# A change to a kernel

A Trainium2 kernel in raw Bass for eight cores. Each change is traced through the code before it is run; then its result is given, and at the end why.

## The inputs

From the reference program:

~~~python
D_MODEL = 2048
BATCH = 2
SEQ = 8192
DEPTH = 1
DEC_BATCH = 128
DEC_SEQ = 4
PAST_LEN = 16384
PAGE_SIZE = 128
HEAD_DIM = 64
N_HEADS = D_MODEL // (2 * HEAD_DIM)
N_KV_HEADS = 4
GROUP = N_HEADS // N_KV_HEADS
ATT_W = N_HEADS * HEAD_DIM
KV_W = N_KV_HEADS * HEAD_DIM
WINDOW = 128
BLOCK = WINDOW
D_CONV = D_MODEL // 2
CONV_W = 31
N_BRANCH = 2
D_FF = 4 * D_MODEL
IN_W = ATT_W + 2 * KV_W + 2 * D_CONV + N_BRANCH * D_MODEL
EPS = 1e-6
NEG = -1e30
ATTN_SCALE = HEAD_DIM ** -0.5
kernel_name = "hybrid_swa_sink_conformer_gated_decode_step"
def setup_inputs(seed: int = 0) -> dict:
    key = jax.random.key(seed)
    ks = jax.random.split(key, 24)
    f32 = jnp.float32
    def nrm(k, shape, scale):
        return jax.random.normal(k, shape, f32) * scale
    return {
        "x_prompt": nrm(ks[0], (BATCH, SEQ, D_MODEL), 1.0),
        "x_sample": nrm(ks[1], (DEC_BATCH, DEC_SEQ, D_MODEL), 1.0),
        "cache_k": nrm(ks[2], (DEPTH, DEC_BATCH, WINDOW, N_KV_HEADS, HEAD_DIM), 1.0),
        "cache_v": nrm(ks[3], (DEPTH, DEC_BATCH, WINDOW, N_KV_HEADS, HEAD_DIM), 1.0),
        "state_conv": nrm(ks[4], (DEPTH, DEC_BATCH, CONV_W - 1, D_CONV), 0.5),
        "norm1_g": 1.0 + nrm(ks[5], (DEPTH, D_MODEL), 0.02),
        "w_in": nrm(ks[6], (DEPTH, D_MODEL, IN_W), D_MODEL ** -0.5),
        "b_gate": nrm(ks[7], (DEPTH, N_BRANCH * D_MODEL), 0.01),
        "sink": nrm(ks[8], (DEPTH, N_HEADS), 0.5),
        "w_attn_o": nrm(ks[9], (DEPTH, ATT_W, D_MODEL), ATT_W ** -0.5),
        "conv_w": nrm(ks[10], (DEPTH, CONV_W, D_CONV), CONV_W ** -0.5),
        "conv_b": nrm(ks[11], (DEPTH, D_CONV), 0.01),
        "cln_g": 1.0 + nrm(ks[12], (DEPTH, D_CONV), 0.02),
        "cln_b": nrm(ks[13], (DEPTH, D_CONV), 0.01),
        "w_conv_o": nrm(ks[14], (DEPTH, D_CONV, D_MODEL), D_CONV ** -0.5),
        "w_out": nrm(ks[15], (DEPTH, D_MODEL, D_MODEL), D_MODEL ** -0.5),
        "norm2_g": 1.0 + nrm(ks[16], (DEPTH, D_MODEL), 0.02),
        "w_up": nrm(ks[17], (DEPTH, D_MODEL, D_FF), D_MODEL ** -0.5),
        "w_down": nrm(ks[18], (DEPTH, D_FF, D_MODEL), D_FF ** -0.5),
        "norm_f_g": 1.0 + nrm(ks[19], (D_MODEL,), 0.02),
    }
~~~

## The kernel

This version passes the check below. Parts that the changes do not touch are left out, as marked.

~~~python
import numpy as np
from contextlib import ExitStack
from dataclasses import dataclass
import concourse.bass as bass
import concourse.mybir as mybir
from concourse.bass_utils import run_bass_kernel_spmd
F32 = mybir.dt.float32
BF16 = mybir.dt.bfloat16
AF = mybir.ActivationFunctionType
ALU = mybir.AluOpType
AX = mybir.AxisListType
D = 2048
DFF = 8192
EPS = 1e-6
NEG = 1e30
SCALE = 0.125
NCORES = 8
NTOK = 2112
GROUPS = [dict(nb=5, b0=0, halo=128, samp=0), dict(nb=6, b0=5, halo=0, samp=0), dict(nb=5, b0=11, halo=0, samp=64)]
TMAX = 768
V_G1, V_G2, V_GF, V_BG, V_CB, V_LG, V_LB, V_SK, V_SS, V_N = 0, 16, 32, 48, 80, 88, 96, 104, 120, 121
class Done:
    def __init__(self, sem, step=1):
        self.sem, self.step, self.n, self.at = sem, step, 0, {}
    def out(self, *key):
        self.n += self.step
        self.at[key] = self.n
        return self.sem, self.step
    def of(self, *key):
        return self, self.at.get(key, 0)
    def all(self):
        return self, self.n
class Counting:
    def wait_ge(self, sem, v):
        return self
    def then_inc(self, sem, v):
        return self
    def matmul(self, **k):
        return self
    def transpose(self, **k):
        return self
    def activation(self, **k):
        return self
    def copy(self, **k):
        return self
    def memset(self, **k):
        return self
    def tensor_copy(self, **k):
        return self
    def tensor_tensor(self, **k):
        return self
    def tensor_scalar(self, **k):
        return self
    def scalar_tensor_tensor(self, **k):
        return self
    def tensor_reduce(self, **k):
        return self
    def copy_predicated(self, **k):
        return self
    def reciprocal(self, **k):
        return self
    def dma_start(self, **k):
        return self
class Engine:
    def __init__(self, e):
        self.e, self.seen = e, {}
    def wait_ge(self, done, v):
        if self.seen.get(id(done), 0) < v:
            self.seen[id(done)] = v
            self.e.wait_ge(done.sem, v)
# ... lines 71 to 89 left out
def build():
    nc = bass.Bass("TRN2", target_bir_lowering=False)
    es = ExitStack()
    with es:
        def din(name, shape, dt=F32):
            return nc.dram_tensor(name, list(shape), dt, kind="ExternalInput").ap()
        def dout(name, shape, dt=F32):
            return nc.dram_tensor(name, list(shape), dt, kind="ExternalOutput").ap()
        xm = din("xm", [16, 128, 128 + NTOK])
# ... lines 99 to 117 left out
        uscr = nc.dram_tensor("uscr", [3, 8, 128, 800], BF16, kind="Internal").ap()
        sscr = nc.dram_tensor("sscr", [8, 128, 560], BF16, kind="Internal").ap()
        def sb(name, shape, dt):
            return es.enter_context(nc.sbuf_tensor(name, list(shape), dt))
        N_ = sb("N", [128, 16 * TMAX], BF16)
        R2 = sb("R2", [128, 16 * TMAX], F32)
        MIX = sb("MIX", [128, 12800], BF16)
        GT = sb("GT", [128, 6400], F32)
        wsl = [sb(f"w{i}", [128, 16, 512], BF16) for i in range(3)]
        TMP = sb("TMP", [128, 2304], F32)
        AT = sb("AT", [128, 4128], BF16)
# ... lines 129 to 139 left out
        RS = sb("RS", [128, TMAX], F32)
# ... lines 141 to 145 left out
        ps = [es.enter_context(nc.psum_tensor(f"ps{i}", [128, 512], F32)) for i in range(8)]
        psb = [p[:, :].bitcast(BF16) for p in ps]
        def done(name, step=1):
            return Done(es.enter_context(nc.semaphore(name)), step)
        MM, AC, VE, PO = done("pe_sums"), done("act_tiles"), done("dve_tiles"), done("pool_tiles")
# ... lines 151 to 154 left out
        L_us = [done(f"stored_u{i}", 16) for i in range(2)]
        L_ss = [done(f"stored_s{i}", 16) for i in range(2)]
        L_ub, L_kc, L_vc, L_vs8 = done("land_ub", 16), done("land_kc", 16), done("land_vc", 16), done("land_vs8", 16)
        L_wd = [done(f"land_wd{i}", 16) for i in range(8)]
        L_X = [done(f"land_X{i}", 16) for i in range(4)]
        L_xr = [done(f"land_xr{i}", 16) for i in range(8)]
        L_y = [done(f"stored_y{i}", 16) for i in range(8)]
        L_o = [done(f"stored_o{i}", 16) for i in range(5)]
        nf = N_[:, :]
# ... lines 164 to 171 left out
        PT = AT[:, 2080:2080 + 2048]
# ... lines 173 to 185 left out
        def mk(g):
            G = Grp()
# ... lines 188 to 209 left out
            def view(nk, c):
                nonlocal o
                v = r2b[:, o:o + nk * c].rearrange("p (k c) -> p k c", c=c)
                o += nk * c
                return v
            G.vt = view(G.nb + 1 + (1 if G.SA else 0), 256)
            G.kT = view(2, G.KW)
            G.uT = view(8, G.UW)
            if G.SA:
                G.ub = view(8, 560).rearrange("p k (r b) -> p k r b", b=16)
                G.qS0 = None
            o = max(o, 16 * G.NM)
            G.qT = view(8, G.NM)
            G.sT = view(8, G.NM)
            assert o <= 32 * TMAX, o
            G.h = r2f[:, 0:16 * G.NM].rearrange("p (k c) -> p k c", c=G.NM)
            G.c = r2f[:, 0:8 * G.NM].rearrange("p (k c) -> p k c", c=G.NM)
            G.mix = mxb[:, 0:16 * G.NM].rearrange("p (k c) -> p k c", c=G.NM)
# ... lines 228 to 257 left out
            G.S, G.R = tf[:, 0:G.NM], tf[:, 768:768 + G.NM]
            return G
        Gs = [mk(g) for g in range(len(GROUPS))]
        slabs = []
        for G in Gs:
            slabs += ([2, 3] if G.HL else [3, 2]) + [0, 1, 5, 4, 6] + list(range(7, 23))
            ups = [[23 + 4 * fb + sl for sl in range(4)] for fb in range(4)]
# ... lines 265 to 272 left out
        def put(kind, G=None, **k):
            it = It(kind, G, **k)
            plan.append(it)
            return it
        def take(r, by, *key):
            at[r] = (at.get(r, -1) + 1) % len(rings[r])
            b = rings[r][at[r]]
            old = held.get(b)
            held[b] = (by, key)
            return b, old
        def slab():
            here[0] += 1
            put("slab", i=here[0])
        def dense(kind, G, by, *key, **k):
            b, free = take("d", by, *key)
            it = put(kind, G, i=here[0], b=b, free=free, **k)
            slab_last[here[0]] = (kind, G.g, it.a, it.m, it.c)
            return it
        nst = [0]
        acc = {}
        def stat(it, which):
            key = (it.G.g, which, it.c)
            it.free2 = acc.get(key)
            if it.free2 is None:
                acc[key] = (AC, ("sq0",) + key)
            else:
                it.n = nst[0]
                nst[0] += 1
                acc[key] = (PO, ("acc", it.n))
            G = it.G
            G.summed[which, it.c] = acc[key]
        nring = [0]
        def run(main, side=None, per=1.0):
            credit = 0.0
            for _ in main:
                credit += per
                while side is not None and credit >= 1.0:
                    credit -= 1.0
                    if next(side, "end") == "end":
                        side = None
            return side
        def drain(g):
            if g is not None:
                for _ in g:
                    pass
        def norm_first(G):
            put("xs_load", G)
            for x in range(2):
                b, free = take("d", AC, "rs", G.g, x)
                put("xs_sq", G, c=x, b=b, free=free)
                put("rstd1", G, c=x, b=b)
                for k in range(16):
                    put("xs_row", G, c=x, m=k)
# ... lines 326 to 339 left out
        def norm_apply(G):
            put("xa", G, m=0, a=1)
            put("xa", G, m=1, a=1)
            yield
            for k in range(16):
                put("xa_row", G, m=k)
                if k + 2 < 16:
                    put("xa", G, m=k + 2, a=1)
                yield
        def ua_stage(G, hf):
            slab()
            for m in range(4):
                for c in range(2):
                    dense("ua", G, AC, "ua", G.g, hf, m, c, a=hf, m=m, c=c)
                    yield
        def ub_stage(G, hf):
            slab()
            if hf == 0:
                put("ub0", G)
            for m in range(4):
                for c in range(2):
                    dense("ub", G, AC, "tu", G.g, hf, m, c, a=hf, m=m, c=c, n=nring[0])
                    nring[0] += 1
                    yield
            put("us", G, a=hf)
# ... lines 365 to 378 left out
        def q_stage(G, hf):
            slab()
            for m in range(4):
                for c in range(2):
                    dense("q", G, VE, "q", G.g, hf, m, c, a=hf, m=m, c=c)
                    yield
# ... lines 385 to 423 left out
        def att_stage(G):
# ... lines 425 to 434 left out
            G.units = units
            for k in range(n + 3):
                x = units[k] if k < n else None
                if 0 <= k - 3 < n:
                    y = units[k - 3]
                    if y[0] == "p":
                        flag = k % 2 == 1
                        b, free = take("O", AC if flag else VE, "ya", G.g, y[2], y[1])
                        put("att_v", G, m=k - 3, u=y, b=b, free=free, flag=flag)
                    else:
                        b, free = take("O", VE, "ya", G.g, 0, "s", y[1])
                        put("smp_v", G, m=k - 3, u=y, b=b, free=free)
                if x and x[0] == "p":
                    b, free = take("S", AC, "cs", G.g, k, 0)
                    b2, free2 = take("S", AC, "cs", G.g, k, 1)
                    fresh = k < 2 or units[k - 1][0] == "s" or units[k - 2][0] == "s" or units[k - 2][2] != x[2]
                    put("att_s1", G, m=k, u=x, b=b, free=free, b2=b2, free2=free2, flag=fresh)
                elif x:
                    b, free = take("S", VE, "sa", G.g, k, 0)
                    b2, free2 = take("S", VE, "sa", G.g, k, 1)
                    put("smp_s", G, m=k, u=x, b=b, free=free, b2=b2, free2=free2)
                if 0 <= k - 2 < n:
                    put("att_n" if units[k - 2][0] == "p" else "smp_n", G, m=k - 2, u=units[k - 2])
                if x is None or x[0] == "p":
                    yield
                if x and x[0] == "p":
                    b, free = take("S", VE, "cp", G.g, k, 0)
                    b2, free2 = take("S", VE, "cp", G.g, k, 1)
                    put("att_s0", G, m=k, u=x, b=b, free=free, b2=b2, free2=free2)
                if 0 <= k - 2 < n:
                    y = units[k - 2]
                    if y[0] == "p":
# ... lines 467 to 475 left out
                yield
        def gate_stage(G, cb, which):
            slab()
            for m in range(4):
                for c in range(2):
                    dense("gate", G, AC, "gate", G.g, which, cb, m, c, a=cb * 2 + which, m=m, c=c)
                    yield
        def mix_stage(G, cb, side=None):
            slab()
            if cb == 0:
                for m in range(4):
                    for c in range(2):
                        dense("ao", G, VE, "ao", G.g, cb, m, c, a=cb, m=m, c=c)
                        yield
                drain(side)
                for c in range(2):
                    for m in range(4):
                        dense("co", G, VE, "co", G.g, cb, m, c, a=cb, m=m, c=c)
                        yield
            else:
                for m in range(4):
                    for c in range(2):
                        dense("ao", G, VE, "ao", G.g, cb, m, c, a=cb, m=m, c=c)
                        dense("co", G, VE, "co", G.g, cb, m, c, a=cb, m=m, c=c)
                        yield
        def fin_stat(G, c, which):
            b, free = take("d", AC, "root", G.g, which, c)
            put("root", G, a=which, c=c, b=b, free=free)
        def out_stage(G):
            for m in range(8):
                put("xr", G, m=m)
            for cb in range(4):
                slab()
                for mm_ in range(4):
                    m = cb * 4 + mm_
                    for c in range(2):
                        stat(dense("out", G, VE, "h", G.g, m, c, m=m, c=c), 0)
                        yield
                    if m + 8 < 16:
                        put("xr", G, m=m + 8)
        def up_stage(G, fb):
            cnt = 0
            for sl in range(4):
                slab()
                for m in range(4):
                    for c in range(2):
                        it = dense("up", G, VE, "rl", G.g, fb, sl * 4 + m, c, a=fb, m=sl * 4 + m, c=c)
                        cnt += 1
                        if fb == 0 and cnt <= 2:
                            fin_stat(G, cnt - 1, 0)
                        put("up_out", G, a=fb, m=sl * 4 + m, c=c, b=it.b, n=nring[0])
                        nring[0] += 1
                        yield
        def dn_stage(G, fb):
            for cb in range(4):
                slab()
                order = [(mm_, c) for mm_ in range(4) for c in range(2)]
                tail = fb == 3 and cb == 3 and G.last
                if tail:
                    order = [(mm_, c) for c in range(2) for mm_ in range(4)]
                for mm_, c in order:
                    it = dense("dn", G, VE, "hd", G.g, fb, cb * 4 + mm_, c, a=fb, m=cb * 4 + mm_, c=c)
                    if fb == 3:
                        stat(it, 1)
                    if tail and c == 1:
                        if mm_ == 1:
                            fin_stat(G, 0, 1)
                        elif mm_ == 2:
                            fin_rows(G, 0, 0, 4)
                        elif mm_ == 3:
                            fin_rows(G, 0, 4, 16)
                    yield
        ny = [0]
        def store(G, m, k, c):
            put("y", G, m=m, a=k, c=c, i=ny[0])
            ny[0] += 1
        def fin_rows(G, c, m0, m1):
            for m in range(m0, m1):
                put("fin1", G, m=m, c=c)
                if m % 4 == 3 and (m < 12 or c == 0):
                    store(G, m - 3, 4, c)
                elif m > 11 and m % 2 == 1 and c == 1:
                    store(G, m - 1, 2, c)
        def fin_stage(G):
            for c in range(2):
                fin_stat(G, c, 1)
            yield
            for m in range(16):
                put("fin", G, m=m)
                if m % 2 == 1:
                    store(G, m - 1, 2, -1)
                yield
# ... lines 568 to 570 left out
        for G in Gs:
# ... lines 572 to 590 left out
            rings["d"] = list(range(8))
            for cb in range(1, 4):
                run(gate_stage(G, cb, 0))
                run(gate_stage(G, cb, 1))
                run(mix_stage(G, cb))
            run(out_stage(G))
            nxt_ = None if G.last else Gs[G.g + 1]
            run(up_stage(G, 0))
            run(up_stage(G, 1))
# ... lines 600 to 615 left out
            def freed(free):
                if free:
                    pe.wait_ge(*free[0].of(*free[1]))
            def landed(it):
                pe.wait_ge(*L_w[it.i % 3].of("slab", it.i))
            def normed(G, kc, lo, n):
                for x, (l0, w) in enumerate(G.th):
                    if l0 < lo + n and lo < l0 + w:
                        pe.wait_ge(*VE.of("nT", G.g, kc, x))
            def from_n(it, out, lo, n, m):
                G, w = it.G, wsl[it.i % 3]
                freed(it.free)
                landed(it)
                for kc in range(16):
                    normed(G, kc, lo, n)
                    ins = e.matmul(out=out, lhsT=w[:, kc, m * 128:(m + 1) * 128], rhs=G.nT[:, kc, lo:lo + n],
                                   start=(kc == 0), stop=(kc == 15))
                ins.then_inc(*MM.out(it.kind, G.g, it.a, it.m, it.c))
# ... lines 634 to 819 left out
        def scalar(e):
            act = Engine(e)
            act.wait_ge(*L_vec.of("vec"))
            for it in plan:
# ... lines 824 to 848 left out
                    e.activation(out=G.uat[:, it.m, c0 - G.ulo:c0 - G.ulo + n], in_=ps[it.b][:, 0:n], func=AF.Copy,
                                 scale=0.5).then_inc(*AC.out("ua", G.g, it.a, it.m, it.c))
                elif kind == "ub0" and not G.HL:
                    act.wait_ge(*AC.of("cu", G.g - 1))
                    e.copy(out=G.uT[:, :, 0:32], in_=cuT[:, :, :]).then_inc(*AC.out("u0", G.g))
                elif kind == "ub":
                    c0, n = G.uc[it.c]
# ... lines 856 to 861 left out
                    e.copy(out=cuT[:, :, :], in_=G.uT[:, :, G.TP:G.TP + 32]).then_inc(*AC.out("cu", G.g))
                elif kind == "kv0":
                    if G.g:
                        for by in L_y:
                            act.wait_ge(*by.of("y", G.g - 1))
                        act.wait_ge(*AC.of("ckT", G.g - 1))
                        e.copy(out=G.kT[:, :, 0:128], in_=ckT[:, :, :]).then_inc(*AC.out("k0", G.g))
# ... lines 869 to 882 left out
                    act.wait_ge(*VE.of("v", G.g, G.nb))
                    e.copy(out=cvt[:, :], in_=G.vt[:, G.nb, :]).then_inc(*AC.out("cvt", G.g))
                elif kind == "conv_out":
                    if it.m == 0:
                        for by in L_us + (L_ss if G.SA else []):
                            act.wait_ge(*by.of(G.g))
                        if G.SA:
                            act.wait_ge(*L_vs8.of(G.g))
                    for j, (c0, n, smp) in enumerate(G.segs):
                        act.wait_ge(*MM.of("conv", G.g, it.m, j))
                        e.activation(out=G.c[:, it.m, c0:c0 + n], in_=ps[it.bs[j]][:, 0:n], func=AF.Identity,
# ... lines 894 to 909 left out
                elif kind == "ln":
                    c0, n = G.ch[it.c]
                    ch = it.m
                    act.wait_ge(*VE.of("r", G.g, ch, it.c))
                    e.activation(out=G.sT[:, ch, c0:c0 + n], in_=G.c[:, ch, c0:c0 + n], func=AF.Silu,
                                 scale=vec[:, V_LG + ch:V_LG + ch + 1],
                                 bias=vec[:, V_LB + ch:V_LB + ch + 1]).then_inc(*AC.out("s", G.g, ch, it.c))
                elif kind == "att_s1":
# ... lines 918 to 921 left out
                    for hh in range(2):
                        act.wait_ge(*MM.of("s", G.g, it.m, 1, hh))
                        e.activation(out=Sp[2 * (it.m % 2) + hh][:, :, 0:128],
                                     in_=ps[it.b2 if hh else it.b][:, :].rearrange("p (g c) -> p g c", g=4),
                                     func=AF.Copy).then_inc(*AC.out("cs", G.g, it.m, hh))
                elif kind == "att_e":
                    act.wait_ge(*VE.of("nm", G.g, it.m))
# ... lines 929 to 1009 left out
        def vector(e):
# ... lines 1011 to 1016 left out
            def norm_row(G, k, x, row):
                lo, n = G.th[x]
                ve.wait_ge(*VE.of("rr", G.g, x))
                e.scalar_tensor_tensor(out=G.nT[:, k, lo:lo + n], in0=row, scalar=vec[:, V_G1 + k:V_G1 + k + 1],
                                       in1=RS[:, lo:lo + n], op0=ALU.mult,
                                       op1=ALU.mult).then_inc(*VE.out("nT", G.g, k, x))
            for it in plan:
                G, kind = it.G, it.kind
                if kind == "const":
                    e.tensor_scalar(out=hbg[:, :], in0=vec[:, V_BG:V_BG + 32], scalar1=0.5, scalar2=None,
                                    op0=ALU.mult).then_inc(*VE.out("cst1"))
                    e.tensor_scalar(out=nsk[:, :], in0=vec[:, V_SK:V_SK + 17], scalar1=-1.0, scalar2=None,
                                    op0=ALU.mult).then_inc(*VE.out("cst"))
                elif kind == "rstd1":
                    lo, n = G.th[it.c]
                    ve.wait_ge(*AC.of("rs", G.g, it.c))
                    e.reciprocal(out=RS[:, lo:lo + n], in_=RS[:, lo:lo + n]).then_inc(*VE.out("rr", G.g, it.c))
                elif kind == "xs_row":
                    ve.wait_ge(*L_xs[it.c][it.m // 4].of("xs"))
# ... lines 1036 to 1041 left out
                elif kind == "ub":
                    c0, n = G.uc[it.c]
                    ch = it.a * 4 + it.m
                    ve.wait_ge(*AC.of("tu", G.g, it.a, it.m, it.c))
                    rg = ring[it.n % 2]
                    t0 = min(c0 + n, G.HL + G.TP)
                    if G.SA and it.c == 1:
                        for out, a0, a1 in ((G.ub[:, ch, 31:35, :].rearrange("p r b -> p (r b)"), t0, G.T),
                                            (ut[:, ch, :], G.T - 96, G.T)):
                            e.scalar_tensor_tensor(out=out, in0=rg[:, a0 - c0:a1 - c0], scalar=1.0,
                                                   in1=G.uat[:, it.m, a0 - G.ulo:a1 - G.ulo], op0=ALU.add,
                                                   op1=ALU.mult).then_inc(*VE.out("ux", ch, a0))
                    e.scalar_tensor_tensor(out=G.uT[:, ch, c0 - G.HL + 32:t0 - G.HL + 32], in0=rg[:, 0:t0 - c0], scalar=1.0,
                                           in1=G.uat[:, it.m, c0 - G.ulo:t0 - G.ulo], op0=ALU.add,
                                           op1=ALU.mult).then_inc(*VE.out("ring", it.n))
                    VE.at["u", G.g, it.a, it.m, it.c] = VE.n
                elif kind == "kv0" and G.g:
                    for by in L_y:
                        ve.wait_ge(*by.of("y", G.g - 1))
                elif kind == "v":
                    t0, w = it.u
# ... lines 1063 to 1066 left out
                    e.tensor_copy(out=G.vt[0:w, it.m, :], in_=ps[it.b][0:w, 0:256]).then_inc(*VE.out("v", G.g, it.m))
                elif kind == "q":
                    c0, n = G.ch[it.c]
                    ve.wait_ge(*MM.of("q", G.g, it.a, it.m, it.c))
                    e.tensor_scalar(out=G.qT[:, it.a * 4 + it.m, c0:c0 + n], in0=ps[it.b][:, 0:n], scalar1=-SCALE,
                                    scalar2=None, op0=ALU.mult).then_inc(*VE.out("q", G.g, it.a, it.m, it.c))
                elif kind == "csum" and it.m:
                    ve.wait_ge(*AC.of("c", G.g, it.m, len(G.segs) - 1))
# ... lines 1075 to 1078 left out
                elif kind == "ln_stat":
                    c0, n = G.ch[it.c]
                    q = tf[:, 1536 + 384 * it.c:1536 + 384 * it.c + n]
                    M, R = G.S1[:, c0:c0 + n], G.S2[:, c0:c0 + n]
                    ve.wait_ge(*AC.of("lnM", G.g, it.c))
                    e.tensor_tensor(out=q, in0=M, in1=M, op=ALU.mult).then_inc(*VE.out("lnq", G.g, it.c))
                    ve.wait_ge(*VE.of("lnq", G.g, it.c))
                    ve.wait_ge(*MM.of("lnV", G.g, 1))
# ... lines 1087 to 1174 left out
                elif kind == "ao":
# ... lines 1176 to 1179 left out
                    e.scalar_tensor_tensor(out=tA, in0=tA, scalar=1.0, in1=ps[it.b][:, 0:n], op0=ALU.add,
                                           op1=ALU.mult).then_inc(*VE.out("ao", G.g, it.a, it.m, it.c))
                elif kind == "co":
                    c0, n = G.ch[it.c]
# ... lines 1184 to 1186 left out
                    e.scalar_tensor_tensor(out=gB, in0=gB, scalar=1.0, in1=ps[it.b][:, 0:n], op0=ALU.add,
                                           op1=ALU.mult).then_inc(*VE.out("co", G.g, it.a, it.m, it.c))
                    ve.wait_ge(*VE.of("ao", G.g, it.a, it.m, it.c))
                    ve.wait_ge(*VE.of("co", G.g, it.a, it.m, it.c))
                    e.tensor_tensor(out=G.mix[:, it.a * 4 + it.m, c0:c0 + n], in0=gB, in1=G.tA[:, it.m, c0:c0 + n],
                                    op=ALU.add).then_inc(*VE.out("mix", G.g, it.a, it.m, it.c))
                elif kind == "out":
                    c0, n = G.ch[it.c]
                    ve.wait_ge(*MM.of("out", G.g, 0, it.m, it.c))
                    ve.wait_ge(*L_xr[it.m % 8].of(G.g, it.m))
                    e.scalar_tensor_tensor(out=G.h[:, it.m, c0:c0 + n], in0=ps[it.b][:, 0:n], scalar=0.5,
                                           in1=G.xr[it.m % 8][:, c0:c0 + n], op0=ALU.mult,
                                           op1=ALU.add).then_inc(*VE.out("h", G.g, it.m, it.c))
                elif kind == "up_out":
                    c0, n = G.ch[it.c]
# ... lines 1202 to 1205 left out
                    e.scalar_tensor_tensor(out=ring[it.n % 2][:, 0:n], in0=ps[it.b][:, 0:n], scalar=0.0,
                                           in1=G.R[:, c0:c0 + n], op0=ALU.max,
                                           op1=ALU.mult).then_inc(*VE.out("rl", G.g, it.a, it.m, it.c))
                elif kind == "dn":
                    c0, n = G.ch[it.c]
# ... lines 1211 to 1233 left out
        def gpsimd(e):
            po = Engine(e)
            def load(j):
                if j >= 3:
                    po.wait_ge(*MM.of(*slab_last[j - 3]))
                e.dma_start(out=wsl[j % 3][:, :, :], in_=w_all[slabs[j]]).then_inc(*L_w[j % 3].out("slab", j))
            for it in plan:
                G, kind = it.G, it.kind
                if kind == "xs_load":
                    po.wait_ge(*L_xs[0][2].of("xs"))
                    load(0)
                    po.wait_ge(*L_xs[1][3].of("xs"))
                    po.wait_ge(*L_w[0].of("slab", 0))
                    load(1)
                elif kind == "slab":
                    if it.i == 0:
                        po.wait_ge(*L_w[1].of("slab", 1))
                    if it.i + 2 < len(slabs):
                        load(it.i + 2)
# ... lines 1253 to 1256 left out
                elif kind == "xa_sq" and it.m:
                    po.wait_ge(*AC.of("xsq", G.g, it.m))
                    po.wait_ge(*PO.of("xadd", G.g, it.m - 1))
                    e.tensor_tensor(out=RS[:, 0:G.T], in0=RS[:, 0:G.T], in1=G.row[it.m % 2],
                                    op=ALU.add).then_inc(*PO.out("xadd", G.g, it.m))
                elif kind == "ub0" and G.SA:
                    for by in L_y:
                        po.wait_ge(*by.of("y", G.g - 1))
                    e.dma_start(out=G.ub[:, :, 0:31, :], in_=stf[:, :, :, :]).then_inc(*L_ub.out(G.g))
                elif kind == "kc":
                    po.wait_ge(*MM.of("dn", G.g - 1, 2, 15, 1))
                    e.dma_start(out=G.Kc, in_=kcf[:, :, :, :]).then_inc(*L_kc.out(G.g))
                    e.dma_start(out=G.vca, in_=cv[0:6].rearrange("b w c -> w b c")).then_inc(*L_vc.out(G.g))
                    e.dma_start(out=G.vcb, in_=cv[6:16].rearrange("b w c -> w b c")).then_inc(*L_vc.out(G.g))
                elif kind == "wd":
                    wi = it.m % G.nwd
                    if it.m >= G.nwd:
                        po.wait_ge(*MM.of("conv", G.g, it.m - G.nwd, len(G.segs) - 1))
                    elif wi < 2 and G.g:
                        po.wait_ge(*MM.of("conv", G.g - 1, 7, len(Gs[G.g - 1].segs) - 1))
                    elif G.g:
                        po.wait_ge(*MM.of("dn", G.g - 1, 3, 15, 1))
                    else:
                        po.wait_ge(*VE.of("nT", 0, 15, 1))
                    e.dma_start(out=G.wd[wi][:, :, :], in_=wdx[it.m]).then_inc(*L_wd[wi].out(G.g, it.m))
                elif kind == "csum" and it.m:
                    po.wait_ge(*AC.of("cq", G.g, it.m))
                    if it.m > 1:
                        po.wait_ge(*PO.of("s2", G.g, it.m - 1))
                    e.tensor_tensor(out=G.S2, in0=G.S2, in1=G.cq, op=ALU.add).then_inc(*PO.out("s2", G.g, it.m))
                elif kind == "ln_e" and it.n % 2 == 0:
# ... lines 1288 to 1309 left out
                elif (kind == "out" or kind == "dn" and it.a == 3) and it.free2:
                    c0, n = G.ch[it.c]
                    q = 1536 + 384 * (it.n % 2)
                    S = G.S[:, c0:c0 + n]
# ... lines 1314 to 1316 left out
        def sync(e):
            sp = Engine(e)
            e.dma_start(out=vec[:, :], in_=vecs[:, :]).then_inc(*L_vec.out("vec"))
            for it in plan:
# ... lines 1321 to 1360 left out
                elif kind == "X":
# ... lines 1362 to 1366 left out
                    else:
                        sp.wait_ge(*VE.of("nT", 0, 15, 1))
                    sp.wait_ge(*L_us[ch // 4].of(G.g))
                    if G.SA:
                        sp.wait_ge(*L_ss[ch // 4].of(G.g))
                    for tap in range(4):
                        e.dma_start(out=G.X[i][32 * tap:32 * tap + 32, :, :],
# ... lines 1374 to 1379 left out
                elif kind == "vs8":
                    vn = G.vt[:, G.nb + 1, :]
                    sp.wait_ge(*VE.of("vs8", G.g))
                    sp.wait_ge(*VE.of("v", G.g, G.nb + 1))
                    for t in range(4):
                        for bb in range(2):
                            e.dma_start(out=vs8[t * 2 + bb:t * 2 + bb + 1, :, :],
                                        in_=vn[t * 16 + bb:t * 16 + bb + 15:2, :]).then_inc(*L_vs8.out(G.g))
                elif kind == "xr":
                    m = it.m
                    if m < 8:
                        sp.wait_ge(*VE.of("mix", G.g, 3, min(3, (3072 * (m % 4 + 1) - 1) // (4 * G.NM)) if m < 4 else 3, 1))
                    else:
                        sp.wait_ge(*VE.of("h", G.g, m - 8, 1))
                    e.dma_start(out=G.xr[m % 8], in_=xm[m, :, 128 + G.off:128 + G.off + G.NM]).then_inc(*L_xr[m % 8].out(G.g, m))
                elif kind == "cache":
                    if G.g == 0:
                        e.dma_start(out=ksn[:, :, :], in_=ck[:, 4:128, :]).then_inc(*L_o[4].out("kc"))
# ... lines 1398 to 1400 left out
                elif kind == "y":
                    m, k, j = it.m, it.a, it.i % 8
                    c0, n = (0, G.NM) if it.c < 0 else G.ch[it.c]
                    sp.wait_ge(*VE.of("fin", G.g, m + k - 1, max(it.c, 0) if it.c >= 0 else 1))
                    sp.wait_ge(*L_y[j].all())
                    e.dma_start(out=yT[m:m + k, :, G.off + c0:G.off + c0 + n].rearrange("k p c -> p k c"),
                                in_=G.h[:, m:m + k, c0:c0 + n]).then_inc(*L_y[j].out("y", G.g))
            for by in [L_vec, L_msk, L_ub, L_kc, L_vc, L_vs8] + L_w + L_us + L_ss + L_wd + L_X + L_xr + L_xa + L_o + L_y:
                sp.wait_ge(*by.all())
        for G in Gs:
            def quad(x, j, bufs=(mxf, gtf)):
                o = (x * 2 + j % 2) * 1536
                return bufs[j // 2][:, o:o + 1536]
            G.quad = quad
        assert Gs[0].T == 768
        for G in Gs:
            G.ya_by = {}
        for it in plan:
# ... lines 1419 to 1424 left out
        for by in every:
# ... lines 1426 to 1428 left out
            def _(e):
                tensor(e)
            @block.scalar
            def _(e):
                scalar(e)
            @block.vector
            def _(e):
                vector(e)
            @block.gpsimd
            def _(e):
                gpsimd(e)
            @block.sync
            def _(e):
                sync(e)
# ... lines 1443 to 1487 left out
    for cb in range(4):
# ... lines 1489 to 1504 left out
        xm = np.ascontiguousarray(np.concatenate([xpc, xsc], axis=0).T.reshape(16, 128, 128 + NTOK))
# ... lines 1506 to 1545 left out
~~~

## The check

Each version is built for the chip and then run in the instruction-level simulator with its race detector on. The run must end, and the outputs must be finite and agree with the reference within bounds. A version can fail by a data race, a semaphore race, a deadlock, NaN or inf, wrong values, a read of memory that it has not written, or a refusal by the build. The simulator fills memory that was never written with NaN and refuses most reads of bytes that still belong to an earlier tile.

## Change 1, to the kernel above

~~~diff
--- before.py
+++ after.py
@@ -214,13 +214,17 @@
                 return v
             G.vt = view(G.nb + 1 + (1 if G.SA else 0), 256)
             G.kT = view(2, G.KW)
+            G.o_kv = (0, o)
             G.uT = view(8, G.UW)
+            G.o_u = (G.o_kv[1], o)
             if G.SA:
                 G.ub = view(8, 560).rearrange("p k (r b) -> p k r b", b=16)
-                G.qS0 = None
+            G.o_ub = (G.o_u[1], o)
             o = max(o, 16 * G.NM)
             G.qT = view(8, G.NM)
+            G.o_q = (o - 8 * G.NM, o)
             G.sT = view(8, G.NM)
+            G.o_s = (o - 8 * G.NM, o)
             assert o <= 32 * TMAX, o
             G.h = r2f[:, 0:16 * G.NM].rearrange("p (k c) -> p k c", c=G.NM)
             G.c = r2f[:, 0:8 * G.NM].rearrange("p (k c) -> p k c", c=G.NM)
@@ -258,6 +262,11 @@
             G.S, G.R = tf[:, 0:G.NM], tf[:, 768:768 + G.NM]
             return G
         Gs = [mk(g) for g in range(len(GROUPS))]
+        def stores_over(G, span):
+            if G.g == 0:
+                return []
+            two = 4 * Gs[G.g - 1].NM
+            return [L_y[j] for j in range(8) if span[0] < two * (j + 1) and two * j < span[1]]
         slabs = []
         for G in Gs:
             slabs += ([2, 3] if G.HL else [3, 2]) + [0, 1, 5, 4, 6] + list(range(7, 23))
@@ -435,6 +444,23 @@
             G.units = units
             for k in range(n + 3):
                 x = units[k] if k < n else None
+                if 0 <= k - 2 < n:
+                    put("att_n" if units[k - 2][0] == "p" else "smp_n", G, m=k - 2, u=units[k - 2])
+                if x and x[0] == "p":
+                    b, free = take("S", AC, "cs", G.g, k, 0)
+                    b2, free2 = take("S", AC, "cs", G.g, k, 1)
+                    fresh = k < 2 or units[k - 1][0] == "s" or units[k - 2][0] == "s" or units[k - 2][2] != x[2]
+                    put("att_s1", G, m=k, u=x, b=b, free=free, b2=b2, free2=free2, flag=fresh)
+                elif x:
+                    b, free = take("S", VE, "sa", G.g, k, 0)
+                    b2, free2 = take("S", VE, "sa", G.g, k, 1)
+                    put("smp_s", G, m=k, u=x, b=b, free=free, b2=b2, free2=free2)
+                if x is None or x[0] == "p":
+                    yield
+                if x and x[0] == "p":
+                    b, free = take("S", VE, "cp", G.g, k, 0)
+                    b2, free2 = take("S", VE, "cp", G.g, k, 1)
+                    put("att_s0", G, m=k, u=x, b=b, free=free, b2=b2, free2=free2)
                 if 0 <= k - 3 < n:
                     y = units[k - 3]
                     if y[0] == "p":
@@ -444,23 +470,6 @@
                     else:
                         b, free = take("O", VE, "ya", G.g, 0, "s", y[1])
                         put("smp_v", G, m=k - 3, u=y, b=b, free=free)
-                if x and x[0] == "p":
-                    b, free = take("S", AC, "cs", G.g, k, 0)
-                    b2, free2 = take("S", AC, "cs", G.g, k, 1)
-                    fresh = k < 2 or units[k - 1][0] == "s" or units[k - 2][0] == "s" or units[k - 2][2] != x[2]
-                    put("att_s1", G, m=k, u=x, b=b, free=free, b2=b2, free2=free2, flag=fresh)
-                elif x:
-                    b, free = take("S", VE, "sa", G.g, k, 0)
-                    b2, free2 = take("S", VE, "sa", G.g, k, 1)
-                    put("smp_s", G, m=k, u=x, b=b, free=free, b2=b2, free2=free2)
-                if 0 <= k - 2 < n:
-                    put("att_n" if units[k - 2][0] == "p" else "smp_n", G, m=k - 2, u=units[k - 2])
-                if x is None or x[0] == "p":
-                    yield
-                if x and x[0] == "p":
-                    b, free = take("S", VE, "cp", G.g, k, 0)
-                    b2, free2 = take("S", VE, "cp", G.g, k, 1)
-                    put("att_s0", G, m=k, u=x, b=b, free=free, b2=b2, free2=free2)
                 if 0 <= k - 2 < n:
                     y = units[k - 2]
                     if y[0] == "p":
@@ -502,7 +511,7 @@
             b, free = take("d", AC, "root", G.g, which, c)
             put("root", G, a=which, c=c, b=b, free=free)
         def out_stage(G):
-            for m in range(8):
+            for m in range(8, 16):
                 put("xr", G, m=m)
             for cb in range(4):
                 slab()
@@ -511,20 +520,23 @@
                     for c in range(2):
                         stat(dense("out", G, VE, "h", G.g, m, c, m=m, c=c), 0)
                         yield
-                    if m + 8 < 16:
-                        put("xr", G, m=m + 8)
         def up_stage(G, fb):
+            late = []
             cnt = 0
             for sl in range(4):
                 slab()
                 for m in range(4):
                     for c in range(2):
                         it = dense("up", G, VE, "rl", G.g, fb, sl * 4 + m, c, a=fb, m=sl * 4 + m, c=c)
+                        late.append((sl * 4 + m, c, it.b))
                         cnt += 1
-                        if fb == 0 and cnt <= 2:
-                            fin_stat(G, cnt - 1, 0)
-                        put("up_out", G, a=fb, m=sl * 4 + m, c=c, b=it.b, n=nring[0])
-                        nring[0] += 1
+                        if fb == 0 and cnt in (3, 4):
+                            fin_stat(G, cnt - 3, 0)
+                        if fb or cnt >= 4:
+                            for m_, c_, b_ in late:
+                                put("up_out", G, a=fb, m=m_, c=c_, b=b_, n=nring[0])
+                                nring[0] += 1
+                            late = []
                         yield
         def dn_stage(G, fb):
             for cb in range(4):
@@ -591,8 +603,12 @@
             rings["d"] = list(range(8))
             for cb in range(1, 4):
                 run(gate_stage(G, cb, 0))
+                put("xr", G, m=3 * cb - 3)
                 run(gate_stage(G, cb, 1))
+                put("xr", G, m=3 * cb - 2)
                 run(mix_stage(G, cb))
+                if cb < 3:
+                    put("xr", G, m=3 * cb - 1)
             run(out_stage(G))
             nxt_ = None if G.last else Gs[G.g + 1]
             run(up_stage(G, 0))
@@ -849,6 +865,8 @@
                     e.activation(out=G.uat[:, it.m, c0 - G.ulo:c0 - G.ulo + n], in_=ps[it.b][:, 0:n], func=AF.Copy,
                                  scale=0.5).then_inc(*AC.out("ua", G.g, it.a, it.m, it.c))
                 elif kind == "ub0" and not G.HL:
+                    for by in stores_over(G, G.o_u):
+                        act.wait_ge(*by.of("y", G.g - 1))
                     act.wait_ge(*AC.of("cu", G.g - 1))
                     e.copy(out=G.uT[:, :, 0:32], in_=cuT[:, :, :]).then_inc(*AC.out("u0", G.g))
                 elif kind == "ub":
@@ -862,7 +880,7 @@
                     e.copy(out=cuT[:, :, :], in_=G.uT[:, :, G.TP:G.TP + 32]).then_inc(*AC.out("cu", G.g))
                 elif kind == "kv0":
                     if G.g:
-                        for by in L_y:
+                        for by in stores_over(G, G.o_kv):
                             act.wait_ge(*by.of("y", G.g - 1))
                         act.wait_ge(*AC.of("ckT", G.g - 1))
                         e.copy(out=G.kT[:, :, 0:128], in_=ckT[:, :, :]).then_inc(*AC.out("k0", G.g))
@@ -883,11 +901,14 @@
                     act.wait_ge(*VE.of("v", G.g, G.nb))
                     e.copy(out=cvt[:, :], in_=G.vt[:, G.nb, :]).then_inc(*AC.out("cvt", G.g))
                 elif kind == "conv_out":
-                    if it.m == 0:
-                        for by in L_us + (L_ss if G.SA else []):
-                            act.wait_ge(*by.of(G.g))
-                        if G.SA:
-                            act.wait_ge(*L_vs8.of(G.g))
+                    lo, hi = 2 * it.m * G.NM, 2 * (it.m + 1) * G.NM
+                    for x in range(2):
+                        if lo < G.o_u[0] + (x + 1) * 4 * G.UW and G.o_u[0] + x * 4 * G.UW < hi:
+                            act.wait_ge(*L_us[x].of(G.g))
+                        if G.SA and hi > G.o_ub[0]:
+                            act.wait_ge(*L_ss[x].of(G.g))
+                    if G.SA:
+                        act.wait_ge(*L_vs8.of(G.g))
                     for j, (c0, n, smp) in enumerate(G.segs):
                         act.wait_ge(*MM.of("conv", G.g, it.m, j))
                         e.activation(out=G.c[:, it.m, c0:c0 + n], in_=ps[it.bs[j]][:, 0:n], func=AF.Identity,
@@ -910,6 +931,8 @@
                 elif kind == "ln":
                     c0, n = G.ch[it.c]
                     ch = it.m
+                    for by in stores_over(G, G.o_s):
+                        act.wait_ge(*by.of("y", G.g - 1))
                     act.wait_ge(*VE.of("r", G.g, ch, it.c))
                     e.activation(out=G.sT[:, ch, c0:c0 + n], in_=G.c[:, ch, c0:c0 + n], func=AF.Silu,
                                  scale=vec[:, V_LG + ch:V_LG + ch + 1],
@@ -1042,6 +1065,8 @@
                 elif kind == "ub":
                     c0, n = G.uc[it.c]
                     ch = it.a * 4 + it.m
+                    for by in stores_over(G, (G.o_u[0], G.o_ub[1])):
+                        ve.wait_ge(*by.of("y", G.g - 1))
                     ve.wait_ge(*AC.of("tu", G.g, it.a, it.m, it.c))
                     rg = ring[it.n % 2]
                     t0 = min(c0 + n, G.HL + G.TP)
@@ -1055,8 +1080,8 @@
                                            in1=G.uat[:, it.m, c0 - G.ulo:t0 - G.ulo], op0=ALU.add,
                                            op1=ALU.mult).then_inc(*VE.out("ring", it.n))
                     VE.at["u", G.g, it.a, it.m, it.c] = VE.n
-                elif kind == "kv0" and G.g:
-                    for by in L_y:
+                elif kind == "kv0":
+                    for by in stores_over(G, G.o_kv):
                         ve.wait_ge(*by.of("y", G.g - 1))
                 elif kind == "v":
                     t0, w = it.u
@@ -1067,6 +1092,8 @@
                     e.tensor_copy(out=G.vt[0:w, it.m, :], in_=ps[it.b][0:w, 0:256]).then_inc(*VE.out("v", G.g, it.m))
                 elif kind == "q":
                     c0, n = G.ch[it.c]
+                    for by in stores_over(G, G.o_q):
+                        ve.wait_ge(*by.of("y", G.g - 1))
                     ve.wait_ge(*MM.of("q", G.g, it.a, it.m, it.c))
                     e.tensor_scalar(out=G.qT[:, it.a * 4 + it.m, c0:c0 + n], in0=ps[it.b][:, 0:n], scalar1=-SCALE,
                                     scalar2=None, op0=ALU.mult).then_inc(*VE.out("q", G.g, it.a, it.m, it.c))
@@ -1195,7 +1222,7 @@
                     ve.wait_ge(*MM.of("out", G.g, 0, it.m, it.c))
                     ve.wait_ge(*L_xr[it.m % 8].of(G.g, it.m))
                     e.scalar_tensor_tensor(out=G.h[:, it.m, c0:c0 + n], in0=ps[it.b][:, 0:n], scalar=0.5,
-                                           in1=G.xr[it.m % 8][:, c0:c0 + n], op0=ALU.mult,
+                                           in1=(G.h[:, it.m, :] if it.m < 8 else G.xr[it.m - 8])[:, c0:c0 + n], op0=ALU.mult,
                                            op1=ALU.add).then_inc(*VE.out("h", G.g, it.m, it.c))
                 elif kind == "up_out":
                     c0, n = G.ch[it.c]
@@ -1260,10 +1287,12 @@
                     e.tensor_tensor(out=RS[:, 0:G.T], in0=RS[:, 0:G.T], in1=G.row[it.m % 2],
                                     op=ALU.add).then_inc(*PO.out("xadd", G.g, it.m))
                 elif kind == "ub0" and G.SA:
-                    for by in L_y:
+                    for by in stores_over(G, G.o_ub):
                         po.wait_ge(*by.of("y", G.g - 1))
                     e.dma_start(out=G.ub[:, :, 0:31, :], in_=stf[:, :, :, :]).then_inc(*L_ub.out(G.g))
                 elif kind == "kc":
+                    for by in stores_over(G, G.o_s):
+                        po.wait_ge(*by.of("y", G.g - 1))
                     po.wait_ge(*MM.of("dn", G.g - 1, 2, 15, 1))
                     e.dma_start(out=G.Kc, in_=kcf[:, :, :, :]).then_inc(*L_kc.out(G.g))
                     e.dma_start(out=G.vca, in_=cv[0:6].rearrange("b w c -> w b c")).then_inc(*L_vc.out(G.g))
@@ -1388,10 +1417,12 @@
                 elif kind == "xr":
                     m = it.m
                     if m < 8:
-                        sp.wait_ge(*VE.of("mix", G.g, 3, min(3, (3072 * (m % 4 + 1) - 1) // (4 * G.NM)) if m < 4 else 3, 1))
+                        sp.wait_ge(*AC.of("s", G.g, 7, 1))
                     else:
-                        sp.wait_ge(*VE.of("h", G.g, m - 8, 1))
-                    e.dma_start(out=G.xr[m % 8], in_=xm[m, :, 128 + G.off:128 + G.off + G.NM]).then_inc(*L_xr[m % 8].out(G.g, m))
+                        i = m - 8
+                        sp.wait_ge(*VE.of("mix", G.g, 3, min(3, (3072 * (i + 1) - 1) // (4 * G.NM)) if i < 4 else 3, 1))
+                    e.dma_start(out=G.h[:, m, :] if m < 8 else G.xr[m - 8],
+                                in_=xm[m, :, 128 + G.off:128 + G.off + G.NM]).then_inc(*L_xr[m % 8].out(G.g, m))
                 elif kind == "cache":
                     if G.g == 0:
                         e.dma_start(out=ksn[:, :, :], in_=ck[:, 4:128, :]).then_inc(*L_o[4].out("kc"))
~~~

### Trace

1. Hunks in order.
   - `mk`: records spans `o_kv`, `o_u`, `o_ub`, `o_q`, `o_s` in bf16 elements of R2 and drops `G.qS0`.
   - `stores_over`: picks those of the 8 `L_y` whose earlier stores overlap a span.
   - `att_stage`: `att_n`/`smp_n` move ahead of the score items, `att_v`/`smp_v` move behind `att_s0`.
   - `out_stage`: puts xr 8..15 at its start; xr 0..7 go to the gate and mix loop.
   - `up_stage`: the first up_outs are deferred and `root` comes at counts 3 and 4.
   - ACT, VE and Pool: whole-`L_y` waits become `stores_over` waits at ub0, kv0, ub, ln, q and kc.
   - `conv_out`: waits go per row.
   - VE `out`: in1 is `G.h` for rows under 8.
   - sync `xr`: rows 0..7 land in `G.h`, rows 8..15 in `G.xr[m - 8]`, both on `L_xr[m % 8]`.

2. Spans. Group 1: nb=6, NM=768. vt is 7*256=1792. With a key width of 896, kT takes 1792, reaching 3584. uT with 800 columns takes 6400, reaching 9984. `max(o, 16*768=12288)`, so qT is 12288..18432 and sT 18432..24576, equal to `32 * TMAX`. `o_q` is read right after qT's view and `o_s` after sT's, each subtracting 8*NM, so both name their own view. The left-out lines give KW and UW, but the recorded spans follow `o` itself.

3. Does `stores_over` pick the right stores? A non-last group puts 8 stores in `fin_stage`, two rows each, `i` from a multiple of 8. So `L_y[j]` of group g-1 stores rows 2j and 2j+1, which in bf16 units start at 2j*2*NM = 4*NM*j. `two = 4 * NM` of the previous group matches. For group 1, prior NM=640, two=2560, and `o_kv`=(0,3584) gives j=0,1. The last group's different stores are never looked up. Each y store is preceded by `sp.wait_ge(*L_y[j].all())`, so the values are cumulative and safe. Group 0 gets an empty list.

4. Are the writers covered once the whole waits go? uT: ACT ub0 and VE ub wait. kT and vt: kv0 waits on both ACT and VE. qT: VE q. sT: ACT ln. ub: the Pool load, and VE's writes through (`o_u[0]`, `o_ub[1]`). Kc's position is left out; its load gained the wait over `o_s`, and that it lies there cannot be read here.

5. `conv_out` per row. Row m of `G.c` covers 2*m*NM..2*(m+1)*NM. Group 1, uT halves 3584..6784 and 6784..9984: row 0 (0..1536) waits on neither, row 2 (3072..4608) on half 0, row 4 (6144..7680) on both, row 7 (10752..12288) on none. By row 7 both were met earlier in the same queue. With samples, rows reaching past `o_ub[0]` wait on both `L_ss`, and `L_vs8` is waited by all. The removed m==0 waits reappear where bytes overlap.

6. Attention order. `take` calls on ring S keep their sequence (cs 0, cs 1, cp 0, cp 1), and ring O keeps one take per k. `att_n` for k-2 now precedes `att_s1` for k, which overwrites `Sp[2 * (it.m % 2) + hh]` of the same parity. `att_v` for k-3 still follows the `att_e` of k-3, put two trips before. The waits themselves are partly left out (lines 918 to 921, 467 to 475). No printed wait points to a later plan item.

7. `up_stage`, fb=0. Dense 1..3, then root c=0 takes a bank, dense 4, root c=1 takes one: 6 of the 8 banks in ring d. Then four up_outs flush in order, and from then on each flushes at once. Roots are before the up_outs that read `G.R`. No bank needed by a held item is asked for before the flush, and fb≥1 flushes every time.

8. Data side of xr 0..7. `G.h[:, m, :]` for m<8 is byte for byte `G.c[:, m, :]`, both from `r2f` with NM columns. The load waits `AC.of("s", G.g, 7, 1)`, the last ln row, whose activation reads `G.c`. Everything older in that span had already been overwritten by c; row 7 ends at 16*NM, at or below qT's start. VE `out` reads and writes the same fp32 span elementwise, which is an ordinary in-place operand. No writer collides.

9. Semaphore side of xr. The key is `L_xr[m % 8].out(G.g, m)`. In group 0, `L_xr[0]` gets 16 for m=0 and 32 for m=8. Before, xr 8 waited `VE.of("h", G.g, 0, 1)`, and that VE item had waited `L_xr[0].of(G.g, 0)`, so the first load had arrived before the second was issued. That wait is gone. Now xr 8 waits only `VE.of("mix", G.g, 3, ..., 1)`.

10. mix depends on ao, co and gate results; the printed items for these do not name `L_xr`. The sole printed waiter on `L_xr` is VE `out`, and that comes after mix in VE's queue. Between xr 0 and xr 8, sync waits on AC "s" and VE "mix" only, in the printed lines. So nothing orders the arrival of load 0 before the issue of load 8.

11. Can sharing a queue close it? The Trainium skill's DMA page says completion is not FIFO per issuing engine, and that two DMAs in flight on one semaphore let `sem ≥ 16·(k+1)` pass early, since each of the 16 engines posts its own +1. VE's `ve.wait_ge(*L_xr[it.m % 8].of(G.g, it.m))` for m=0 asks for 16; engines finishing both loads can supply counts from load 8 while an engine of load 0 is still outstanding. That wait can thus be met by different increments. The same holds for m=1..7 with 9..15, in each group.

12. Does a distance in time remove it? xr 0 is put after the first gate slab of cb=1, long before out. xr 7 is put after the second gate slab of cb=3 and xr 15 at `out_stage`, one mix stage apart. So arrival first is very likely in practice, and values would likely be right, yet the order is only by time. `y` guards against just this with `L_y[j].all()`; xr has no such line.

13. Across groups: group 1's xr 0 waits AC "s" of group 1, which lies behind group 0's out items on VE that waited for 32. That boundary is ordered.

14. Weighing. Space, spans, conv rows, attention order and the in-place add hold up on the printed lines. The fault met first is the shared `L_xr[m % 8]`: a wait for 16 while a second DMA can also increment. It arises on structure in every group, so a race detector should report a semaphore race, ahead of a data race on `G.h`. The doubt left is whether the detector credits in-order completion on one queue, or a left-out sync line waits in between.

Verdict before the run: it fails with a semaphore race (chance of passing: 23 in 100).

### Result

The version failed with a semaphore race.

~~~text
SemaphoreRace: DVE (I-30018) waits for semaphore $139 land_xr0 >= 16, which can be met by SP (I-35099) (incremented it to 16) and also by SP (I-35108) (incremented it to 32): on hardware the wait may pass after either.
~~~

## Trying a fix

Steps 9 to 11 found it: DVE's wait for `land_xr0` >= 16 is row 0's, I-35099 is load 0 and I-35108 load 8. The sync queue must see load i land before issuing load i + 8; waiting there covers all eight semaphores and every group.

~~~diff
--- before.py
+++ after.py
@@ -1421,4 +1421,5 @@
                     else:
                         i = m - 8
+                        sp.wait_ge(*L_xr[i].of(G.g, i))
                         sp.wait_ge(*VE.of("mix", G.g, 3, min(3, (3072 * (i + 1) - 1) // (4 * G.NM)) if i < 4 else 3, 1))
                     e.dma_start(out=G.h[:, m, :] if m < 8 else G.xr[m - 8],
~~~

Load i + 8 is now issued after the increments counted by the wait for load i, so its increments cannot meet that wait. Load i is always earlier in the plan and needs nothing from load i + 8, so no deadlock should arise; counts and space stay unchanged. The main risk is a second, hidden fault: group 1's conv_out rows reach 12288, past its `o_u` end at 9984, so the narrowed store waits may leave a gap unless left-out waits order it. Chance of passing: 70 in 100.

The patched version passed the check.

The run confirms that the added wait removes the reported race, and no second fault showed; the patched version was not run on a chip. The patch cures the fault. It gives up the overlap of load i with load i + 8 and holds the sync items behind that wait. "The sync queue must see load i land" is too strong: a separate semaphore for each of the 16 rows in `L_xr` would also serve.

## Why change 1 failed

The message and the Trainium skill's page on DMA both point to the deciding rule: a wait counts increments, not loads, so it is safe only if an uncounted increment is ordered after the wait or after those it counts. Before the change, `VE.of("h", G.g, m - 8, 1)` gave that order.

A chip could be harmed: VE could read part of `G.h` before row 0 lands, though the long gap makes it unlikely (not run).

The trace in hindsight. The forecast was right, and steps 9 to 11 decided it.

Step 10 has a false detail: VE `out` is not the sole printed waiter on `L_xr`, since sync's closing loop over `L_xr` also runs `sp.wait_ge(*by.all())`. That loop comes after every load, so it orders nothing here and the conclusion stands. Step 1 is loose too: only the waits at kv0 and at Pool's ub0 replace whole-`L_y` waits, while those at ACT's ub0, ub, ln, q and kc are new.

The first result settles step 14's doubt: for these two increments the detector does not credit queue order, and no unseen line orders the pair. Step 4 also leaves `conv_out` out of its writers: in group 1, rows 6 and 7 (9216..12288) overlap the earlier store 4 (10240..12800), whose first printed wait is now the one at VE's `q`, and the lines that order `q` before these rows are left out. Steps 4 and 6 rested partly on left-out lines; the pass of the patched version bears them out in the simulator only.

To carry over. When a change moves a load ahead of the consumer wait that used to precede it, check whether that load shares a semaphore with an earlier load not yet waited for; if so, the earlier wait can be met by either.
